# A change to a kernel

A Trainium2 kernel in raw Bass. Each change is traced through the code before it is run; then its result is given, and at the end why.

## The inputs

From the reference program:

~~~python
D_MODEL = 1024
BATCH = 1
SEQ = 256
DEPTH = 2
CHUNK = 64
Q_BLOCK = 128
HEAD_DIM = 64
ROPE_DIM = HEAD_DIM // 4
ROPE_THETA = 500000.0
RMS_EPS = 1e-6
A_HEADS = D_MODEL // (2 * HEAD_DIM)
A_WIDTH = A_HEADS * HEAD_DIM
B_HEADS = D_MODEL // (4 * HEAD_DIM)
B_QK_WIDTH = B_HEADS * 2 * HEAD_DIM
B_VDIM = 2 * HEAD_DIM
B_WIDTH = B_HEADS * B_VDIM
C_WIDTH = D_MODEL // 2
CONV_W = 3
D_HEADS = D_MODEL // (2 * HEAD_DIM)
D_WIDTH = D_HEADS * HEAD_DIM
D_LEFT_CHUNKS = 8
D_BAND = (D_LEFT_CHUNKS + 1) * CHUNK
REL_CLIP = 128
X_HEADS = 4
X_HEAD_DIM = D_MODEL // X_HEADS
N_MEM = 256
D_FF = 2816
N_EVEN = (DEPTH + 1) // 2
N_ODD = DEPTH // 2
EVEN_SIZES = (A_WIDTH, A_WIDTH, A_WIDTH, A_HEADS, B_QK_WIDTH, B_QK_WIDTH, B_WIDTH)
ODD_SIZES = (C_WIDTH, C_WIDTH, C_WIDTH, D_WIDTH, D_WIDTH, D_WIDTH)
EVEN_IN = 3 * A_WIDTH + A_HEADS + 2 * B_QK_WIDTH + B_WIDTH
ODD_IN = 3 * C_WIDTH + 3 * D_WIDTH
EVEN_MIX = A_WIDTH + B_WIDTH
ODD_MIX = C_WIDTH + D_WIDTH
DEPTH_2 = 1
def setup_inputs(seed=0):
    out = dict(first_inputs(seed))
    for name, value in second_inputs(seed + 1).items():
        if name != "x":
            out[name + "_2"] = value
    return out
def setup_inputs(seed=0):
    import zlib
    import numpy as np
    out = dict(_drawn_inputs(seed))
    spreads = {}
    factors = {'odd_qk_gains': 8.0,
     'x_qk_gains': 5.368,
     'norm_mix_2': 8.0,
     'sinks_2': 40.457,
     'lam_re_2': 64.0,
     'lam_im_2': 52.568,
     'log_step_2': 60.296,
     'b_re_2': 64.0,
     'b_im_2': 64.0,
     'c_re_2': 64.0,
     'c_im_2': 64.0,
     'norm_ffn_2': 3.965,
     'norm_final_2': 7.986}
    for name, (base, spread) in spreads.items():
        noise = np.random.default_rng([zlib.crc32(name.encode()), seed]).standard_normal(out[name].shape)
        drawn = base * np.exp(spread * noise) if base else spread * noise
        out[name] = jnp.asarray(drawn.astype(out[name].dtype))
    for name, factor in factors.items():
        out[name] = (out[name] * factor).astype(out[name].dtype)
    return out
~~~

## The kernel

This version passes the check below. Parts that the changes do not touch are left out, as marked.

~~~python
import math
from contextlib import ExitStack
import numpy as np
import concourse.bass as bass
from concourse import mybir
F32 = mybir.dt.float32
F32R = mybir.dt.float32r
I32 = mybir.dt.int32
ALU = mybir.AluOpType
ACT = mybir.ActivationFunctionType
AX = mybir.AxisListType.X
P = 128
# ... lines 13 to 18 left out
SLOT = 1024
NRAW = 4
NSPLIT = 3
# ... lines 22 to 32 left out
CONST_N = 904 + 128
# ... lines 34 to 57 left out
    def take(self):
        out, self.free = self.free, []
        return out
    def put(self, *toks):
        self.free += toks
# ... lines 63 to 66 left out
    def next(self):
        b = self.bufs[self.n % len(self.bufs)]
        self.n += 1
        return b
class Queue:
    def __init__(self, eng, sem):
        self.eng, self.sem, self.count, self.seen = eng, sem, 0, {}
    def wait(self, toks):
# ... lines 75 to 84 left out
    def op(self, fn, after=(), inc=True):
        self.wait(after)
        ins = fn(self.eng)
        if not inc:
            return None
        self.count += 1
        ins.then_inc(self.sem, 1)
        return (self.sem, self.count)
    def last(self):
        return (self.sem, self.count) if self.count else None
# ... lines 95 to 97 left out
def build_in(nc, D, ctx, plan):
    def sb(name, shape, dt=F32):
        return ctx.enter_context(nc.sbuf_tensor(name, shape, dt))
# ... lines 101 to 106 left out
    sp = Queue(nc.sync, newsem("s_sp"))
    dsem = {}
    def dma(q, out, in_, name, after=()):
        if name not in dsem:
            dsem[name] = [newsem("d_" + name), 0]
        d = dsem[name]
        d[1] += 16
        q.wait(after)
        q.eng.dma_start(out, in_).then_inc(d[0], 16)
        return (d[0], d[1])
    def snapshot():
        return [q.last() for q in (pe, act, dve, pool)]
    raw = [sb(f"raw{i}", [P, SLOT]) for i in range(NRAW)]
# ... lines 120 to 122 left out
    hT = [sb(f"hT{i}", [P, 8, 256], F32R) for i in range(2)]
# ... lines 124 to 126 left out
    S_rot = Rot([R1[:, 512 * i:512 * i + 512] for i in range(4)])
# ... lines 128 to 130 left out
    R2 = sb("R2", [P, 4096])
    xkT = R2[:, 0:2048].rearrange("p (k t) -> p k t", k=8)
    xv = R2[:, 2048:4096].rearrange("p (t n) -> p t n", t=2)
    vsb = sb("vsb", [P, 2, 512])
    O = sb("O", [P, 2, 1024])
    M = sb("M", [P, 2, 1024])
    cumT = M[0:8, 0, 512:1024].rearrange("p (a n) -> p a n", a=2)
    biasA = sb("biasA", [P, 8, 256])
    biasB = sb("biasB", [P, 8, 256])
    gates = [xkT.rearrange("p k t -> p (k t)").rearrange("p (t n) -> p t n", t=2), xv, O[:, :, :]]
    fs_rot = Rot([biasA[:, 2 * i:2 * i + 2, :].rearrange("p a b -> p (a b)") for i in range(4)])
    fa_rot = Rot([biasB[:, 2 * i:2 * i + 2, :].rearrange("p a b -> p (a b)") for i in range(4)])
    sqj_rot = Rot([sb(f"sqj{i}", [P, 512])[:, :] for i in range(2)])
    cst = sb("cst", [P, CONST_N])
    gcol = sb("gcol", [P, 112])
    rows = sb("rows", [112, P])
    st = sb("st", [P, 1700])
    evg = sb("evg", [P, 4, 64])
    odg = sb("odg", [P, 2, 64])
# ... lines 150 to 156 stand in the diff
    ssr = R1[0:16, 2304:2688].rearrange("p (a n) -> p a n", a=3)
    lsr = R1[0:16, 2688:2690]
    rope = sb("rope", [P, 2, 2, 8])
    rtmp_rot = Rot([sb(f"rtmp{i}", [P, 4, 8, 8])[:, :, :, :] for i in range(1)])
# ... lines 161 to 167 stand in the diff
    pq = [M[:, :, :].rearrange("p r (j n) -> p r j n", j=4), pq0[1]]
    spill = nc.dram_tensor("phases", (4, P, 2048), F32, kind="Internal").ap()
    tabs = M[:, 0, :].rearrange("p (a j n) -> p a j n", a=2, j=4)
    uT = vsb[:, :, :].rearrange("p a n -> p (a n)").rearrange("p (k t) -> p k t", k=4)
    banks = [Buf(ctx.enter_context(nc.psum_tensor(f"b{i}", [P, 512], F32))) for i in range(8)]
    gpair = [(banks[0], banks[1]), (banks[2], banks[3])]
    gcount = [0]
    tb = [banks[4], banks[5], banks[6]]
    tcount = [0]
# ... lines 177 to 183 stand in the diff
        assert stn[0] <= 1700, stn
        return st[:, stn[0] - n:stn[0]]
    ident = cst[:, 0:128]
    tri = cst[:, 128:256]
    ones = cst[:, 256:384]
    maskc = cst[:, 384:640]
    maskb = cst[:, 640:896]
    inv8 = cst[:, 896:904]
    flip = cst[:, 904:1032]
    def sel(h, n):
        return cst[0:8, h:h + 1].to_broadcast([8, n])
    def v(d):
# ... lines 196 to 202 stand in the diff
            dma(sp, rows[88:96, :], v("norm_ffn_2").rearrange("l (k p) -> (l k) p", p=P), "rows"),
            dma(sp, rows[96:108, :], v("odd_conv_w").rearrange("o w (k p) -> (o w k) p", p=P), "rows"),
            dma(sp, rows[108:112, :], v("d_skip_2").rearrange("l (k p) -> (l k) p", p=P), "rows")][-1]
    tsm = [dma(pool, evg[:, :, :].rearrange("p a b -> p (a b)"), bc_rows(v("even_qk_gains"), 256), "sm"),
# ... lines 207 to 213 stand in the diff
           dma(pool, ssr[:, 1, :], v("lam_im_2").rearrange("l (j a) p -> (l j) (a p)", a=2), "sm"),
           dma(pool, lsr[:, :], v("log_step_2").rearrange("l (j a) -> (l j) a", a=2), "sm")][-1]
    tz = pool.op(lambda e: e.memset(BL[:, :, :, :], 0.0))
    for ri, nm in enumerate(("b_re_2", "b_im_2")):
        src = v(nm).rearrange("l (j a) p h -> a p (l j) h", a=2)
        for a in range(2):
            tbl = dma(pool, BL[64 * a:64 * a + 64, ri, :, 16 * a:16 * a + 16], src[a], "bl", [tz])
# ... lines 221 to 225 left out
    def advance(upto):
        if plan is None:
            return
        while stage["split"] < min(upto + 1, len(plan)):
            j = stage["split"]
            while stage["loaded"] < min(j + NRAW, len(plan)):
                i = stage["loaded"]
                stage["loaded"] += 1
                name, l, k0, nk, pieces = plan[i]
# ... lines 235 to 252 left out
    def piece(name, l, k0, nk, pieces):
        j = stage["used"]
        stage["used"] += 1
        entry = (name, l, k0, nk, tuple(pieces))
        order.append(entry)
        if plan is not None:
            assert plan[j] == entry, (plan[j], entry)
        advance(j + NSPLIT - 1)
        n = nk * sum(w for _, w in pieces)
        hi, lo = (a[j % NSPLIT][:, 0:n].rearrange("p (k n) -> p k n", k=nk) for a in (whi, wlo))
        return hi, lo, splittok.get(j, []), j
    def release(j, tok):
        spfree[j % NSPLIT] = tok
    def per_piece(width):
        return SLOT // width
    def products(bank_ap, a, b, start, stop, after, inc, skip=False):
        (ah, al), (bh, bl) = a, b
        pe.op(lambda e: e.matmul(bank_ap, ah, bh, start=start, stop=False, skip_group_check=skip), after, inc=False)
        pe.op(lambda e: e.matmul(bank_ap, ah, bl, start=False, stop=False, skip_group_check=skip), inc=False)
        return pe.op(lambda e: e.matmul(bank_ap, al, bh, start=False, stop=stop, skip_group_check=skip), inc=inc)
# ... lines 273 to 278 stand in the diff
                return got
# ... lines 280 to 286 stand in the diff
            hi, lo, tok, j = piece(W[0], W[1], k0, nk, pieces)
            if k0 and middle:
                middle()
                middle = None
            for kk in range(nk):
                kt = k0 + kk
# ... lines 293 to 299 stand in the diff
            release(j, r)
# ... lines 301 to 307 stand in the diff
            nk = min(per_piece(width), KT - k0)
            hi, lo, tok, j = piece(W[0], W[1], k0, nk, pieces)
            for kk in range(nk):
                kt = k0 + kk
# ... lines 312 to 318 stand in the diff
                        done[m // 2] = r
            release(j, r)
        return pair, done
    def rsqrt(src, n, after):
        y, t = stat(n), stat(n)
        yi, ti = y.bitcast(I32), t.bitcast(I32)
        r = dve.op(lambda e: e.tensor_scalar(ti, src.bitcast(I32), 1, None, ALU.logical_shift_right), after)
        r = dve.op(lambda e: e.tensor_scalar(yi, ti, -1.0, 1597463007.0, ALU.mult, ALU.add), [r])
        for _ in range(3):
            r = dve.op(lambda e: e.tensor_tensor(t, y, y, ALU.mult), [r])
            r = dve.op(lambda e: e.scalar_tensor_tensor(out=t, in0=t, scalar=-0.5, in1=src, op0=ALU.mult,
                                                        op1=ALU.mult), [r])
            r = dve.op(lambda e: e.scalar_tensor_tensor(out=y, in0=t, scalar=1.5, in1=y, op0=ALU.add,
                                                        op1=ALU.mult), [r])
        return y, r
    def rstd(ss, n, count, after):
        ms = stat(n)
# ... lines 336 to 348 stand in the diff
            r = dve.op(lambda e: e.tensor_copy(hi, src), list(after) + list(free))
# ... lines 350 to 390 stand in the diff
        if pick == "act" or (pick is None and evac_n[0] % 2):
            return act.op(lambda e: e.activation(dst, src, ACT.Copy), after)
        return dve.op(lambda e: e.tensor_copy(dst, src), after)
    def add_x(bank, t, n0, scale, tok):
        r = dve.op(lambda e: e.scalar_tensor_tensor(out=x[:, t, n0:n0 + 512], in0=bank.ap[:, :], scalar=scale,
                                                    in1=x[:, t, n0:n0 + 512], op0=ALU.mult, op1=ALU.add), [tok])
        bank.put(r)
        return r
    def both(T, k0=0):
        return lambda kt, t: tuple(a[:, k0 + kt, t * P:(t + 1) * P] for a in T)
# ... lines 401 to 415 stand in the diff
        nch = F // (P * per)
        acc = banks[0:4]
        pair = (banks[4], banks[5])
        accfree = [b.take() for b in acc]
        aTfree = [oTb.take(), []]
        aTfree[1] = list(aTfree[0])
        tcnt = [0]
        made = {}
        def turn(c, toks, bufs):
            def go():
                out = []
                for g in range(per // 2):
                    b = banks[6 + tcnt[0] % 2]
                    tcnt[0] += 1
                    fb = b.take()
                    for i in range(2):
                        for t in range(2):
                            jj = 2 * g + i
# ... lines 434 to 462 left out
        fin = [None] * 4
        middle = None
        for c in range(nch):
            pcs = [(256 * c, 256), (F + 256 * c, 256)] if gated else [(512 * c, 512)]
            _, done = gemm(both(hT), 8, (names[0], l), pcs, hr, pair, middle)
            toks, bufs = [], []
            for t in range(2):
# ... lines 470 to 478 left out
                pair[t].put(r)
                s.put(r)
                toks.append(r)
                bufs.append(a)
# ... lines 483 to 496 stand in the diff
    pending = []
    late = []
    def finish_late():
        while late:
            f, into = late.pop(0)
# ... lines 502 to 519 left out
    def head_prep(bank, tok, nh, hd, gain, dst, k0, t, rope_on=False, dstfree=()):
# ... lines 521 to 523 left out
        ss = stat(nh)
# ... lines 525 to 527 left out
        r = dve.op(lambda e: e.tensor_tensor(n3, bank.ap[:, 0:w].rearrange("p (h d) -> p h d", h=nh),
                                             rs.unsqueeze(2).to_broadcast([P, nh, hd]), ALU.mult), [r])
        bank.put(r)
        r = pool.op(lambda e: e.tensor_tensor(n3, n3, gain.unsqueeze(1).to_broadcast([P, nh, hd]), ALU.mult),
                    [r, tsm])
        if rope_on:
            tmp = rtmp_rot.next()
            ft = tmp.take()
            q = tmp.ap
# ... lines 537 to 543 stand in the diff
            tmp.put(r)
        nt = w // P
        def finish():
            b = nextbank()
            fb = b.take()
            for i in range(nt):
                r2 = pe.op(lambda e, i=i: e.transpose(b.ap[:, i * P:(i + 1) * P], sq.ap[:, i * P:(i + 1) * P], ident),
                           [r, tgc] + fb, inc=(i == nt - 1))
            r3 = evac(dst[:, k0:k0 + nt, t * P:(t + 1) * P], b.ap[:, 0:nt * P].rearrange("p (k n) -> p k n", k=nt),
# ... lines 553 to 557 left out
    def softmax_group(s, nh, nk, tok, sink=None):
        s3 = s.ap[:, 0:nh * nk].rearrange("p (h k) -> p h k", h=nh)
        nm, sm = stat(nh), stat(nh)
# ... lines 561 to 578 left out
        fb = b.take()
# ... lines 580 to 662 left out
    def transpose_out(src_cols, k0, toks, oT_free):
        out = []
        for g in range(2):
# ... lines 666 to 673 left out
            hi, lo = flat(oT, k0 + 2 * g, 2)
# ... lines 675 to 679 left out
    tg = {}
    b0 = nextbank()
    r = pe.op(lambda e: e.transpose(b0.ap[:, 0:112], rows[:, :], cst[0:112, 0:112]), [tcst, trow])
    tgc = dve.op(lambda e: e.tensor_copy(gcol[:, :], b0.ap[:, 0:112]), [r])
    b0.put(tgc)
    def trig_prep():
        r = dve.op(lambda e: e.tensor_copy(posf[:, :], posr[:, :]), [tsm])
        r0 = dve.op(lambda e: e.tensor_copy(ssr[:, 2, :].rearrange("p (a n) -> p a n", a=2),
                                            lsr[:, :].unsqueeze(2).to_broadcast([16, 2, 64])), [tsm])
        b = nextbank()
        fb = b.take()
        pe.op(lambda e: e.transpose(b.ap[:, 0:2], posf[:, :], cst[0:2, 0:2]), [r, tcst] + fb, inc=False)
        for i in range(3):
            r = pe.op(lambda e, i=i: e.transpose(b.ap[:, 16 + 16 * i:32 + 16 * i], ssr[:, i, :], cst[0:16, 0:16]),
                      [r0], inc=(i == 2))
        ang = stat(32)
        raw = stat(64)
        r = dve.op(lambda e: e.tensor_copy(raw[:, :], b.ap[:, 0:64]), [r])
        b.put(r)
        rdt = act.op(lambda e: e.activation(SM[:, 0, :], raw[:, 48:64], ACT.Exp), [r])
        lr, li = raw[:, 16:32], raw[:, 32:48]
        for t in range(2):
            r = dve.op(lambda e, t=t: e.tensor_scalar(ang[:, 8 * t:8 * t + 8], inv8, raw[:, t:t + 1], None, ALU.mult),
                       [r])
        r = dve.op(lambda e: e.tensor_tensor(ang[:, 16:32], li, SM[:, 0, :], ALU.mult), [r, rdt])
        k, kh, kl, pk = stat(32), stat(32), stat(32), pieces_of_two_pi()
        r = dve.op(lambda e: e.tensor_scalar(k, ang, 1.0 / TWO_PI, MAGIC, ALU.mult, ALU.add), [r])
        r = dve.op(lambda e: e.tensor_scalar(k, k, MAGIC, None, ALU.subtract), [r])
        r = dve.op(lambda e: e.tensor_scalar(kh, k, 1.0 / 2048, MAGIC, ALU.mult, ALU.add), [r])
        r = dve.op(lambda e: e.tensor_scalar(kh, kh, MAGIC, 2048.0, ALU.subtract, ALU.mult), [r])
        r = dve.op(lambda e: e.tensor_tensor(kl, k, kh, ALU.subtract), [r])
        for kk, pp in ((kh, pk[0]), (kl, pk[0]), (kh, pk[1]), (kl, pk[1]), (kh, pk[2]), (kl, pk[2]), (k, pk[3])):
# ... lines 712 to 715 left out
        na = stat(32)
        r2 = dve.op(lambda e: e.tensor_scalar(na, ang, -1.0, None, ALU.mult), [r])
        r2 = dve.op(lambda e: e.tensor_tensor(na, na, ang, ALU.min), [r2])
        r2 = dve.op(lambda e: e.tensor_scalar(na, na, math.pi / 2, None, ALU.add), [r2])
        sn, cs = stat(32), stat(32)
        r1 = act.op(lambda e: e.activation(sn, ang, ACT.Sin), [r])
        r2 = act.op(lambda e: e.activation(cs, na, ACT.Sin), [r2])
        r = dve.op(lambda e: e.tensor_copy(rope[:, 0, :, :].rearrange("p a b -> p (a b)"), cs[:, 0:16]), [r2])
        tro = dve.op(lambda e: e.tensor_copy(rope[:, 1, :, :].rearrange("p a b -> p (a b)"), sn[:, 0:16]), [r1])
# ... lines 725 to 728 left out
        rm = act.op(lambda e: e.activation(SM[:, 1, :], w[0], ACT.Exp), [r])
        def tt(o, a, b_, op, after):
            return dve.op(lambda e: e.tensor_tensor(o, a, b_, op), after)
# ... lines 732 to 734 left out
        tt(w[2], lr, lr, ALU.mult, [])
        r = tt(w[3], li, li, ALU.mult, [])
        r = tt(w[2], w[2], w[3], ALU.add, [r])
        rd = dve.op(lambda e: e.reciprocal(w[2], w[2]), [r])
        r = tt(w[3], w[0], lr, ALU.mult, [rd])
        r = tt(w[4], w[1], li, ALU.mult, [])
        r = tt(w[3], w[3], w[4], ALU.add, [r])
        r = tt(SM[:, 4, :], w[3], w[2], ALU.mult, [r])
        r = tt(w[4], w[1], lr, ALU.mult, [r])
# ... lines 744 to 758 stand in the diff
            for J in range(4):
                r2 = pe.op(lambda e, b=b, ri=ri, J=J: e.transpose(
                    b.ap[:, J * P:(J + 1) * P], BL[:, ri, 4 * J:4 * J + 4, :].rearrange("p j h -> p (j h)"), ident),
                    [r] + fb, inc=(J == 3))
            tbt = dve.op(lambda e, b=b, ri=ri: e.tensor_copy(BT[:, ri, :, :].rearrange("p J c -> p (J c)"), b.ap[:, :]),
# ... lines 764 to 771 stand in the diff
    def phase_table(J):
        t = pq0[J % 2]
        r = [pool.op(lambda e: e.tensor_copy(t[:, ri, :, 0:1], SM[:, 2 + ri, 4 * J:4 * J + 4].unsqueeze(2)),
                     [tg["sm"], spilled.get(J - 2)]) for ri in range(2)]
        n = 1
        while n < 256:
            c, s = t[:, 0, :, 0:n], t[:, 1, :, 0:n]
            cw = t[:, 0, :, n - 1:n].to_broadcast([P, 4, n])
            sw = t[:, 1, :, n - 1:n].to_broadcast([P, 4, n])
            u1, u2 = tabs[:, 0, :, 0:n], tabs[:, 1, :, 0:n]
            for out, (a, b_), op in ((0, (cw, sw), ALU.subtract), (1, (sw, cw), ALU.add)):
                ra = pool.op(lambda e: e.tensor_tensor(u1, c, a, ALU.mult), r)
# ... lines 784 to 787 left out
        spilled[J] = dma(pool, spill[J], early[J % 2].rearrange("p k t -> p (k t)"), f"spill{J}", [ro])
    def load_table(J):
        src = spill[J].rearrange("p (r n) -> p r n", r=2)
        dst = M[:, :, :] if J % 2 == 0 else kT.rearrange("p (r j) n -> p r (j n)", r=2)
        ptab[J] = dma(pool, dst, src, f"tab{J % 2}", pqb[J % 2].take() + [spilled[J]])
    def mem_load():
        fr = xnb.take()
# ... lines 795 to 801 stand in the diff
    def cross_kv_fillers(l):
        W = ("x_w_kv", l)
        xg_r = []
        out = {"k": [], "v": []}
        xkfree = xkv.take()
        txg = dma(pool, xg[:, :, :].rearrange("p a b -> p (a b)"), bc_rows(v("x_qk_gains")[l], 512), "xg", xgfree[:])
# ... lines 808 to 826 left out
        fillers.extend([chunk(c) for c in range(4)])
        return out, KG
    xgfree = []
    def cross_attention(xready, l, kvout, KG):
        hr = norm_T(x, xready, (5 * l + 2) * 8, hTb)
# ... lines 832 to 842 left out
        ready = qr + kvout["k"]
# ... lines 844 to 880 left out
        outr = []
# ... lines 882 to 886 left out
        toks, pl = project_x(both(oT), 8, ("x_w_o", l), outr, 1.0)
        oTb.put(pl)
        return toks
    def even_mixer(xready):
        hr = norm_T(x, xready, 8, hTb)
        snap = snapshot() + R1free
        W = ("even_w_in", 0)
        lhs = both(hT)
        qr, vr = [], []
        def chunk_qk(c0, gi, dst, rope_on, acc, dfree):
            pair, done = gemm(lhs, 8, W, [(c0, 512)], hr)
# ... lines 898 to 929 stand in the diff
                per = 512 // nk
                for h0 in range(0, 8, per):
                    b = nextbank()
                    fb = b.take()
                    for i in range(per):
                        h = h0 + i
                        pe.op(lambda e, b=b, i=i, h=h, nk=nk: e.matmul(
                            b.ap[:, i * nk:(i + 1) * nk], sel(h, P), cumT[:, 1, 0:nk], start=True, stop=False),
# ... lines 938 to 953 left out
        pair, done = gemm(lhs, 8, W, [(1024, 512)], hr)
# ... lines 955 to 960 left out
        R = {}
# ... lines 962 to 991 left out
        outr = transpose_out(0, 0, ot, oTf)
# ... lines 993 to 1003 left out
        fin = []
# ... lines 1005 to 1069 left out
        toks, pl = project_x(both(oT), 8, ("even_w_out", 0), outr, 1.0)
# ... lines 1071 to 1073 left out
    vfree = Buf(None)
    mem_read = []
    def odd_mixer(xready):
        hr = norm_T(x, xready, (5 + 1) * 8, hTb)
        snap = snapshot()
        W = ("odd_w_in", 0)
        lhs = both(hT)
# ... lines 1081 to 1096 left out
        for n, (c0, dst) in enumerate(((1536, qT), (2048, kT))):
# ... lines 1098 to 1100 left out
        pair, done = gemm(lhs, 8, W, [(2560, 512)], hr)
# ... lines 1102 to 1109 left out
        R = {}
        uc = biasB
        def f_conv(which, c0):
            def start():
# ... lines 1114 to 1116 left out
                def consume():
# ... lines 1118 to 1143 left out
                    else:
                        R["o"] = []
                        for m in range(2):
# ... lines 1147 to 1150 left out
                            hi, lo = flat(oT, 2 * m, 2)
# ... lines 1152 to 1155 left out
        fillers.extend([f_conv("c", 512), f_conv("h", 1024), f_conv("b", 0)])
        kvout, KG = cross_kv_fillers(1)
        q_at = lambda h, t: qT[64 * (h % 2):64 * (h % 2) + 64, h // 2, t * P:(t + 1) * P]
        k_at = lambda h, nk: kT[64 * (h % 2):64 * (h % 2) + 64, h // 2, 0:nk]
        def bias_at(heads, t):
            return biasA[:, heads[0]:heads[-1] + 1:2, 256 - P * (t + 1):256], tbias
        ot = head_attention(q_at, k_at, lambda h, kt: vsb[:, kt, 64 * h:64 * h + 64], qr, vr, bias_at, snap, 512)
# ... lines 1163 to 1169 stand in the diff
    def second_mixer(xready):
        hr = norm_T(x, xready, 80, hTb)
        snap = snapshot()
        W = ("w_in_2", 0)
        lhs = both(hT)
        rhs = lambda kt: tuple(a[:, kt, :] for a in hT)
        tal = [dma(pool, (biasA, biasB)[i][:, :, :], v("alibi")[i], f"al{i}", snap) for i in range(2)]
        tzc = [pool.op(lambda e: e.memset(CL[ri], 0.0), snap) for ri in range(2)][-1]
        for ri, nm in enumerate(("c_re_2", "c_im_2")):
            src = v(nm).rearrange("l (J g) h p -> g h (l J) p", g=8)
# ... lines 1180 to 1220 left out
        pair, done = gemm_T(rhs, 8, W, [(768, 512)], hr)
# ... lines 1222 to 1245 left out
        slices.extend(f_gate(c) for c in range(4))
# ... lines 1247 to 1277 left out
        slices.extend(f_gate(c) for c in (4, 5))
# ... lines 1279 to 1290 left out
                b.put(*snap2)
        crbuf = [Buf(CR[:, i]) for i in range(2)]
        tcr = {}
        def project_of(J):
            buf = crbuf[J % 2]
            fc = buf.take()
            for ri in range(2):
                b = nextbank()
                r = pe.op(lambda e: e.transpose(b.ap[:, 0:P], CL[ri][:, J, :], ident), [tcl] + b.take())
                dst = bass.AP(buf.ap.tensor, buf.ap.offset + 512 * ri, [[2048, P], [160, 4], [1, 32]])
                r = dve.op(lambda e: e.tensor_scalar(dst, b.ap[:, 0:P].rearrange("p (j c) -> p j c", j=4),
                                                     -1.0 if ri else 1.0, None, ALU.mult), [r, tzr] + fc)
                b.put(r)
            tcr[J] = r
# ... lines 1305 to 1317 stand in the diff
            T1, T2 = T.ap[:, 0], T.ap[:, 1]
            dve.op(lambda e: e.tensor_tensor(T1, b3, c, ALU.mult), [r, ptab[J]] + T.take())
            r = dve.op(lambda e: e.tensor_tensor(T2, b3, s, ALU.mult))
            b.put(r)
            r1 = pool.op(lambda e: e.tensor_tensor(X.ap[:, 0, :], T1[:, 0, :], T2[:, 1, :], ALU.add), [r] + X.take())
            r2 = pool.op(lambda e: e.tensor_tensor(X.ap[:, 1, :], T1[:, 1, :], T2[:, 0, :], ALU.subtract), [r])
            return T, X, (r1, r2)
        def turn_forth(J, jj, T, X, rx):
# ... lines 1326 to 1338 left out
            r1 = pool.op(lambda e: e.tensor_tensor(X.ap[:, 0, :], T1[:, 0, :], T2[:, 1, :], ALU.subtract), [r])
# ... lines 1340 to 1342 left out
        def project(J, jj, X, rh):
            fy = ob.take() if jj == 0 else []
            for ri in range(2):
                r = pe.op(lambda e: e.matmul(
                    ob.ap[:, 0:256], crbuf[J % 2].ap[:, ri, P * jj:P * jj + P], X.ap[:, ri, :],
                    start=(jj == 0 and ri == 0), stop=(jj == 3 and ri == 1)), rh + [tcr[J]] + fy, inc=(ri == 1))
            X.put(r)
            if jj < 3:
                return
            crbuf[J % 2].put(r)
            r = dve.op(lambda e: e.scalar_tensor_tensor(
                out=zin[:, J, :], in0=uT[:, J, :], scalar=gcol[:, 108 + J:109 + J], in1=ob.ap[:, 0:256], op0=ALU.mult,
                op1=ALU.add), [r] + snap2)
            ob.put(r)
            rz.append(r)
            if J + 2 < 4:
# ... lines 1359 to 1373 stand in the diff
        drain_fill()
        fh = hTb.take()
        for J in range(4):
            rz2[J] = halves(hT[0][:, J, :], hT[1][:, J, :], zin[:, J, :], [rz2[J]], fh)
        gated(both(oT), 4, ("w_o_swa_2", 0), outa, 0)
# ... lines 1379 to 1402 left out
        outr = []
        fo = oTb.take()
        for c in range(2):
            for g in range(2):
                b = nextbank()
                fb = b.take()
                for i in range(2):
                    for t in range(2):
                        col = 512 * c + (2 * g + i) * P
                        r = pe.op(lambda e, i=i, t=t, col=col, b=b: e.transpose(
                            b.ap[:, (2 * i + t) * P:(2 * i + t + 1) * P], M[:, t, col:col + P], ident),
                            [mtok[(c, t)]] + fb, inc=(i == 1 and t == 1))
                k0 = 4 * c + 2 * g
                hi, lo = flat(oT, k0, 2)
                r2 = halves(hi, lo, b.ap[:, :], [r], fo)
                b.put(r2)
                outr.append(r2)
        toks, pl = project_x(both(oT), 8, ("w_out_2", 0), outr, 1.0)
# ... lines 1421 to 1440 stand in the diff
    tok = ffn(tok, (5 + 4) * 8, 1, ("ffn2_w_in", "ffn2_w_out"), 2816, True, 0.5)
    tok = second_mixer(tok)
    tok = ffn(tok, 88, 0, ("w_ff1_2", "w_ff2_2"), 4096, False, 1.0)
    fsn = snapshot()
    tgf = dma(pool, M[:, 0, :], bc_rows(v("norm_final_2"), 1024), "gf", fsn)
    r, tr = row_rstd(x, tok)
    ends = []
# ... lines 1448 to 1454 stand in the diff
    return order
NAMES = ['x', 'mem', 'positions', 'ln_gains', 'ffn1_w_in', 'ffn1_w_out', 'ffn2_w_in', 'ffn2_w_out', 'even_w_in',
         'even_f_bias', 'even_qk_gains', 'even_lambda', 'even_subln_gain', 'even_w_out', 'odd_w_in', 'odd_conv_w',
         'odd_qk_gains', 'odd_rel_bias', 'odd_w_out', 'x_w_q', 'x_w_kv', 'x_qk_gains', 'x_w_o', 'norm_mix_2', 'w_in_2',
# ... lines 1459 to 1482 left out
    _, plan = program(None)
    nc, _ = program(plan)
    r = run(nc, [arrays], core_ids=[0])
    return np.asarray(r.results[0]["out"])
~~~

## The check

Each version is built for the chip and then run in the instruction-level simulator with its race detector on. The run must end, and the outputs must be finite and agree with the reference within bounds. A version can fail by a data race, a semaphore race, a deadlock, NaN or inf, wrong values, a read of memory that it has not written, or a refusal by the build. The simulator fills memory that was never written with NaN and refuses most reads of bytes that still belong to an earlier tile.

## Change 1, to the kernel above

~~~diff
--- before.py
+++ after.py
@@ -150,7 +150,7 @@
     xg = sb("xg", [P, 2, 256])
     sublng = sb("sublng", [P, 128])
     lamp = sb("lamp", [P, 4, 64])
-    fbias = sb("fbias", [P, 8])
+    fbias = sb("fbias", [8, 1])
     sinkb = sb("sinkb", [P, 8])
     posr = R1[0:2, 2048:2176].bitcast(I32)
     posf = R1[0:2, 2176:2304]
@@ -161,7 +161,7 @@
     SM = sb("SM", [P, 8, 16])
     BT = sb("BT", [P, 2, 4, 128])
     CR = biasA[:, :, :].rearrange("p (c r a) n -> p c r (a n)", c=2, r=2)
-    BL = biasB[:, 0:4, :].rearrange("p a (b h) -> p (a b) h", h=32).rearrange("p (r j) h -> p r j h", r=2)
+    BL = R2[:, 0:1024].rearrange("p (r j h) -> p r j h", r=2, h=32)
     CL = [b.ap.rearrange("p (j n) -> p j n", j=4) for b in sqj_rot.bufs]
     early = [qT, kT]
     pq0 = [a.rearrange("p (r j) n -> p r j n", r=2) for a in early]
@@ -177,7 +177,7 @@
     ob = banks[7]
     def nextbank():
         tcount[0] += 1
-        return tb[(tcount[0] - 1) % 3]
+        return tb[(tcount[0] - 1) % len(tb)]
     stn = [0]
     def stat(n):
         stn[0] += n
@@ -196,7 +196,7 @@
         return D[d]
     def bc_rows(ap1d, n):
         return bass.AP(ap1d.tensor, ap1d.offset, [[0, P], [1, n]])
-    tx = [dma(sp, x[:, t, :], v("x").rearrange("b (t p) d -> t p (b d)", p=P)[t], f"x{t}") for t in range(2)]
+    tx = [[dma(sp, x[:, t, :], v("x").rearrange("b (t p) d -> t p (b d)", p=P)[t], f"x{t}")] * 2 for t in range(2)]
     tcst = dma(sp, cst[:, :], v("consts"), "cst")
     trow = [dma(sp, rows[0:80, :], v("ln_gains").rearrange("l j (k p) -> (l j k) p", p=P), "rows"),
             dma(sp, rows[80:88, :], v("norm_mix_2").rearrange("l (k p) -> (l k) p", p=P), "rows"),
@@ -207,7 +207,7 @@
            dma(pool, odg[:, :, :].rearrange("p a b -> p (a b)"), bc_rows(v("odd_qk_gains"), 128), "sm"),
            dma(pool, sublng[:, :], bc_rows(v("even_subln_gain"), 128), "sm"),
            dma(pool, lamp[:, :, :].rearrange("p a b -> p (a b)"), bc_rows(v("even_lambda"), 256), "sm"),
-           dma(pool, fbias[:, :], bc_rows(v("even_f_bias"), 8), "sm"),
+           dma(pool, fbias[:, :], v("even_f_bias").rearrange("a b -> b a"), "sm"),
            dma(pool, sinkb[:, :], bc_rows(v("sinks_2"), 8), "sm"),
            dma(pool, posr[:, :], v("positions").rearrange("b (t p) -> (b t) p", p=P), "sm"),
            dma(pool, ssr[:, 0, :], v("lam_re_2").rearrange("l (j a) p -> (l j) (a p)", a=2), "sm"),
@@ -273,6 +273,8 @@
     def nextpair():
         gcount[0] += 1
         return gpair[(gcount[0] - 1) % 2]
+    def at(ready, kt, KT):
+        return [ready[kt * len(ready) // KT]]
     def gemm(*args):
         for got in gemm_steps(*args):
             if got:
@@ -280,7 +282,7 @@
     def gemm_steps(lhs, KT, W, pieces, lhs_ready, pair=None, middle=None):
         pair = pair or nextpair()
         width = sum(w for _, w in pieces)
-        first = list(lhs_ready) + pair[0].take() + pair[1].take()
+        first = pair[0].take() + pair[1].take()
         done = [None, None]
         for k0 in range(0, KT, per_piece(max(width, 256))):
             nk = min(per_piece(max(width, 256)), KT - k0)
@@ -293,7 +295,7 @@
                 for t in range(2):
                     last = kt == KT - 1 or (kk == nk - 1 and t == 1)
                     r = products(pair[t].ap[:, 0:width], lhs(kt, t), (hi[:, kk, :], lo[:, kk, :]), kt == 0,
-                                 kt == KT - 1, tok + first, last)
+                                 kt == KT - 1, tok + first + at(lhs_ready, kt, KT), last)
                     first = []
                     if kt == KT - 1:
                         done[t] = r
@@ -301,7 +303,7 @@
             yield (pair, done) if k0 + nk == KT else None
     def gemm_T(rhs, KT, W, pieces, rhs_ready, mtiles=4):
         pair = nextpair()
-        first = list(rhs_ready) + pair[0].take() + pair[1].take()
+        first = pair[0].take() + pair[1].take()
         done = [None, None]
         width = sum(w for _, w in pieces)
         for k0 in range(0, KT, per_piece(width)):
@@ -312,7 +314,7 @@
                 for m in range(mtiles):
                     cs = slice(P * m, P * m + P)
                     r = products(pair[m // 2].ap[:, 256 * (m % 2):256 * (m % 2) + 256], (hi[:, kk, cs], lo[:, kk, cs]),
-                                 rhs(kt), kt == 0 and m % 2 == 0, kt == KT - 1, tok + first,
+                                 rhs(kt), kt == 0 and m % 2 == 0, kt == KT - 1, tok + first + at(rhs_ready, kt, KT),
                                  kt == KT - 1 or (kk == nk - 1 and m == mtiles - 1), True)
                     first = []
                     if kt == KT - 1:
@@ -336,13 +338,33 @@
         r = dve.op(lambda e: e.tensor_scalar(ms, ss, 1.0 / count, 1e-6, ALU.mult, ALU.add), after)
         return rsqrt(ms, n, [r])
     def row_rstd(src, ready):
-        ss = stat(2)
+        ss = stat(4).rearrange("p (t n) -> p t n", t=2)
+        ms = stat(2)
+        fx = xnb.take()
         ra = []
         for t in range(2):
-            r = act.op(lambda e, t=t: e.activation(O[:, t, :], src[:, t, :], ACT.Square, accum_out=ss[:, t:t + 1]),
-                       [ready[t]] + xnb.take())
-            ra.append(r)
-        return rstd(ss, 2, 1024, ra)
+            for n in range(2):
+                cs = slice(512 * n, 512 * n + 512)
+                ra.append(act.op(lambda e: e.activation(O[:, t, cs], src[:, t, cs], ACT.Square,
+                                                        accum_out=ss[:, t, n:n + 1]), [ready[t][n]] + fx))
+        y, u, h = stat(2), stat(2), stat(2)
+        yi, ui = y.bitcast(I32), u.bitcast(I32)
+        r = dve.op(lambda e: e.tensor_tensor(ms, ss[:, :, 0], ss[:, :, 1], ALU.add), ra)
+        r = dve.op(lambda e: e.tensor_scalar(ms, ms, 1.0 / 1024, 1e-6, ALU.mult, ALU.add), [r])
+        rh = dve.op(lambda e: e.tensor_scalar(h, ms, -0.5, None, ALU.mult), [r])
+        r = dve.op(lambda e: e.tensor_scalar(ui, ms.bitcast(I32), 1, None, ALU.logical_shift_right), [r])
+        r = dve.op(lambda e: e.tensor_scalar(yi, ui, -1.0, 1597463007.0, ALU.mult, ALU.add), [r])
+        r = [[r, rh]] * 2
+        for _ in range(3):
+            for t in range(2):
+                yt, ut = y[:, t:t + 1], u[:, t:t + 1]
+                r[t] = [dve.op(lambda e: e.scalar_tensor_tensor(out=ut, in0=yt, scalar=h[:, t:t + 1], in1=yt,
+                                                                op0=ALU.mult, op1=ALU.mult), r[t])]
+            for t in range(2):
+                yt, ut = y[:, t:t + 1], u[:, t:t + 1]
+                r[t] = [dve.op(lambda e: e.scalar_tensor_tensor(out=yt, in0=ut, scalar=1.5, in1=yt, op0=ALU.add,
+                                                                op1=ALU.mult), r[t])]
+        return y, r
     xnb = Buf(O)
     def halves(hi, lo, src, after, free=(), turn=0):
         if turn:
@@ -350,41 +372,37 @@
         else:
             r = act.op(lambda e: e.activation(hi, src, ACT.Copy), list(after) + list(free))
         return dve.op(lambda e: e.tensor_tensor(lo, src, hi.bitcast(F32), ALU.subtract), [r] + list(free))
-    def norm_T(src, ready, g0, dst):
-        r, tr = row_rstd(src, ready)
-        fr = []
-        tn = [dve.op(lambda e: e.tensor_scalar(O[:, 0, :], src[:, 0, :], r[:, 0:1], None, ALU.mult), [tr] + fr),
-              act.op(lambda e: e.activation(O[:, 1, :], src[:, 1, :], ACT.Copy, scale=r[:, 1:2]), [tr] + fr)]
+    def norm_rows(src, ready):
+        y, r = row_rstd(src, ready)
+        return [dve.op(lambda e: e.tensor_scalar(O[:, 0, :], src[:, 0, :], y[:, 0:1], None, ALU.mult), r[0]),
+                act.op(lambda e: e.activation(O[:, 1, :], src[:, 1, :], ACT.Copy, scale=y[:, 1:2]), r[1])]
+    def norm_turn(tn, g0, dst):
         fd = dst.take()
         out = []
-        for t in range(2):
-            for g in range(2):
-                b = nextbank()
-                fb = b.take()
-                for i in range(4):
-                    kt = 4 * g + i
-                    r2 = pe.op(lambda e, b=b, i=i, kt=kt, t=t: e.transpose(
-                        b.ap[:, i * P:(i + 1) * P], O[:, t, kt * P:(kt + 1) * P], ident), [tn[t], tgc] + fb,
-                        inc=(i == 3))
-                s = S_rot.next()
-                fs = s.take()
-                s3 = s.ap.rearrange("p (k n) -> p k n", k=4)
-                if t == 0:
-                    r3 = dve.op(lambda e: e.tensor_tensor(
-                        s3, b.ap[:, :].rearrange("p (k n) -> p k n", k=4),
-                        gcol[:, g0 + 4 * g:g0 + 4 * g + 4].unsqueeze(2).to_broadcast([P, 4, P]), ALU.mult), [r2] + fs)
-                else:
-                    for i in range(4):
-                        kt = 4 * g + i
-                        r3 = act.op(lambda e: e.activation(s3[:, i, :], b.ap[:, i * P:(i + 1) * P], ACT.Copy,
-                                                           scale=gcol[:, g0 + kt:g0 + kt + 1]), [r2] + fs)
-                b.put(r3)
-                hi, lo = (dst.ap[n][:, 4 * g:4 * g + 4, t * P:(t + 1) * P] for n in range(2))
-                r3 = halves(hi, lo, s3, [r3], fd, t)
-                s.put(r3)
-                out.append(r3)
-        xnb.put(r2)
+        for g in range(4):
+            b = nextbank()
+            fb = b.take()
+            for i in range(2):
+                for t in range(2):
+                    kt = 2 * g + i
+                    r = pe.op(lambda e: e.transpose(b.ap[:, (2 * i + t) * P:(2 * i + t + 1) * P],
+                                                    O[:, t, kt * P:(kt + 1) * P], ident), [tn[t], tgc] + fb,
+                              inc=(i == 1 and t == 1))
+            kts = [2 * g, 2 * g + 1]
+            gain = [gcol[:, g0 + kt:g0 + kt + 1] for kt in kts]
+            src = [b.ap[:, 256 * i:256 * i + 256] for i in range(2)]
+            hi, lo = ([a[:, kt, :] for kt in kts] for a in dst.ap)
+            for i in range(2):
+                rh = act.op(lambda e: e.activation(hi[i], src[i], ACT.Copy, scale=gain[i]), [r] + fd)
+            for i in range(2):
+                out.append(dve.op(lambda e: e.scalar_tensor_tensor(out=lo[i], in0=src[i], scalar=gain[i],
+                                                                   in1=hi[i].bitcast(F32), op0=ALU.mult,
+                                                                   op1=ALU.subtract), [rh] + fd))
+            b.put(out[-1])
+        xnb.put(r)
         return out
+    def norm_T(src, ready, g0, dst):
+        return norm_turn(norm_rows(src, ready), g0, dst)
     evac_n = [0]
     def evac(dst, src, after, pick=None):
         evac_n[0] += 1
@@ -401,15 +419,15 @@
     def flat(T, k0, n):
         return [a[:, k0:k0 + n, :].rearrange("p k t -> p (k t)") for a in T]
     def project_x(lhs, KT, W, ready, scale):
-        toks = [None, None]
+        toks = [[None] * 2 for _ in range(2)]
         for c in range(2):
             pair, done = gemm(lhs, KT, W, [(512 * c, 512)], ready)
             for t in range(2):
-                toks[t] = add_x(pair[t], t, 512 * c, scale, done[t])
+                toks[t][c] = add_x(pair[t], t, 512 * c, scale, done[t])
         return toks, pe.last()
     hTb = Buf(hT)
     oTb = Buf(oT)
-    def ffn(xready, g0, l, names, F, gated, scale):
+    def ffn(xready, g0, l, names, F, gated, scale, between={}):
         hr = norm_T(x, xready, g0, hTb)
         snap = snapshot()
         per = 2 if gated else 4
@@ -483,14 +501,18 @@
             if c:
                 output(c - 1)
             middle = turn(c, toks, bufs)
+            if c in between:
+                tb[:] = banks[6:8]
+                between[c]()
+                tb[:] = banks[4:7]
         hTb.put(pe.last())
         middle()
         output(nch - 1)
         oTb.put(pe.last())
-        toks = [None, None]
+        toks = [[None] * 2 for _ in range(2)]
         for t in range(2):
             for n in range(2):
-                toks[t] = add_x(acc[2 * t + n], t, 512 * n, scale, fin[2 * t + n])
+                toks[t][n] = add_x(acc[2 * t + n], t, 512 * n, scale, fin[2 * t + n])
         return toks
     fillers = []
     slices = []
@@ -537,7 +559,7 @@
             x1, x2 = n3[:, :, 0:8], n3[:, :, 8:16]
             cb = rope[:, 0, t, :].unsqueeze(1).to_broadcast([P, nh, 8])
             sb_ = rope[:, 1, t, :].unsqueeze(1).to_broadcast([P, nh, 8])
-            rr = [dve.op(lambda e, i=i, a=a, b=b: e.tensor_tensor(q[:, i, :, :], a, b, ALU.mult), [r, trope] + ft)
+            rr = [dve.op(lambda e, i=i, a=a, b=b: e.tensor_tensor(q[:, i, :, :], a, b, ALU.mult), [r, tg["rope"]] + ft)
                   for i, (a, b) in enumerate(((x1, cb), (x2, sb_), (x2, cb), (x1, sb_)))][-1]
             dve.op(lambda e: e.tensor_tensor(x1, q[:, 0, :, :], q[:, 1, :, :], ALU.subtract), [rr])
             r = dve.op(lambda e: e.tensor_tensor(x2, q[:, 2, :, :], q[:, 3, :, :], ALU.add), [rr])
@@ -744,15 +766,22 @@
         r = tt(w[5], w[0], li, ALU.mult, [])
         r = tt(w[4], w[4], w[5], ALU.subtract, [r])
         tf = tt(SM[:, 5, :], w[4], w[2], ALU.mult, [r])
+        tg["sm"] = tf
+        return tro
+    def input_matrices():
+        tf = tg["sm"]
+        def tt(o, a, b_, op, after):
+            return dve.op(lambda e: e.tensor_tensor(o, a, b_, op), after)
         fre = SM[:, 4, :].unsqueeze(2).to_broadcast([P, 16, 32])
         fim = SM[:, 5, :].unsqueeze(2).to_broadcast([P, 16, 32])
-        tA, tB, tC, tD = (biasA[:, 2 * i:2 * i + 2, :].rearrange("p a (b h) -> p (a b) h", h=32) for i in range(4))
+        tA, tB, tC, tD = (R2[:, 1024 + 512 * i:1536 + 512 * i].rearrange("p (j h) -> p j h", h=32) for i in range(4))
         tt(tA, BL[:, 0, :, :], fre, ALU.mult, [tf, tbl])
         tt(tB, BL[:, 1, :, :], fim, ALU.mult, [])
         tt(tC, BL[:, 1, :, :], fre, ALU.mult, [])
         r = tt(tD, BL[:, 0, :, :], fim, ALU.mult, [])
         tt(BL[:, 0, :, :], tA, tB, ALU.subtract, [r])
-        r = tt(BL[:, 1, :, :], tC, tD, ALU.add, [r])
+        return tt(BL[:, 1, :, :], tC, tD, ALU.add, [r])
+    def input_turn(r):
         for ri in range(2):
             b = nextbank()
             fb = b.take()
@@ -764,8 +793,7 @@
                          [r2])
             b.put(tbt)
         tg["bt"] = tbt
-        tg["sm"] = tf
-        return tro
+        xkv.put(tbt)
     pqb = [Buf(p) for p in pq]
     ptab = {}
     spilled = {}
@@ -795,7 +823,7 @@
         tm = [dma(pool, M[:, t, :], v("mem").rearrange("b (t p) d -> t p (b d)", p=P)[t], "mem", fr + mfree[:])
               for t in range(2)]
         xnb.put(*fr)
-        return [tm[-1], tm[-1]]
+        return [[tm[-1]] * 2] * 2
     mfree = []
     mTb = Buf(mT)
     xkv = Buf(None)
@@ -898,32 +926,26 @@
             def consume():
                 return [head_prep(pair[t], done[t], 8, 64, evg[:, gi, :], dst, 0, t, rope_on, dfree) for t in range(2)]
             return consume
-        pair, done = gemm(lhs, 8, W, [(1536, 8)], hr)
-        fz, fn_, lf = [], [], []
-        for t in range(2):
-            z, na, mn = stat(8), stat(8), stat(8)
-            r = dve.op(lambda e, t=t, z=z: e.tensor_tensor(z, pair[t].ap[:, 0:8], fbias[:, :], ALU.add), [done[t], tsm])
-            pair[t].put(r)
-            r = dve.op(lambda e, z=z, na=na: e.tensor_scalar(na, z, -1.0, None, ALU.mult), [r])
-            r = dve.op(lambda e, z=z, na=na: e.tensor_tensor(na, na, z, ALU.min), [r])
-            rm = dve.op(lambda e, z=z, mn=mn: e.tensor_scalar(mn, z, 0.0, None, ALU.min))
-            r = act.op(lambda e, na=na: e.activation(na, na, ACT.Exp), [r])
-            fz.append((na, mn, r, rm))
-        for t in range(2):
-            na, mn, r, rm = fz[t]
-            r = act.op(lambda e, na=na: e.activation(na, na, ACT.Ln, bias=1.0), [r])
-            lg = stat(8)
-            r = dve.op(lambda e, na=na, mn=mn, lg=lg: e.tensor_tensor(lg, mn, na, ALU.subtract), [r, rm])
-            lf.append((lg, r))
+        b = nextbank()
+        fb = b.take()
+        for k0 in range(0, 8, 4):
+            hi, lo, tok, j = piece(W[0], W[1], k0, 4, [(1536, 8)])
+            for kk in range(4):
+                r = products(b.ap[0:8, 0:256], (hi[:, kk, :], lo[:, kk, :]), tuple(a[:, k0 + kk, :] for a in hT),
+                             k0 + kk == 0, k0 + kk == 7, tok + fb + [hr[k0 + kk]], kk == 3)
+            release(j, r)
+        z, na = (M[0:8, 1, 512 + 256 * i:768 + 256 * i] for i in range(2))
+        r = dve.op(lambda e: e.tensor_scalar(z, b.ap[0:8, 0:256], fbias[:, :], None, ALU.add), [r, tsm] + mem_read)
+        b.put(r)
+        r = dve.op(lambda e: e.scalar_tensor_tensor(out=na, in0=z, scalar=-1.0, in1=z, op0=ALU.mult, op1=ALU.min), [r])
+        rm = dve.op(lambda e: e.tensor_scalar(z, z, 0.0, None, ALU.min), [r])
+        r = act.op(lambda e: e.activation(na, na, ACT.Exp), [r])
+        r = act.op(lambda e: e.activation(na, na, ACT.Ln, bias=1.0), [r])
+        r = dve.op(lambda e: e.tensor_tensor(z, z, na, ALU.subtract), [r, rm])
+        r = dve.op(lambda e: e.tensor_tensor_scan(cumT[:, 0, :], cst[0:8, 256:257].to_broadcast([8, 256]), z, 0.0,
+                                                  ALU.mult, ALU.add), [r])
+        r1 = dve.op(lambda e: e.tensor_scalar(cumT[:, 1, :], cumT[:, 0, :], -1.0, None, ALU.mult), [r])
         def logf_sums():
-            b = nextbank()
-            fb = b.take()
-            pe.op(lambda e: e.matmul(b.ap[0:8, 0:256], lf[0][0], cst[:, 128:384], start=True, stop=False),
-                  [lf[0][1], lf[1][1]] + fb, inc=False)
-            r = pe.op(lambda e: e.matmul(b.ap[0:8, 128:256], lf[1][0], tri, start=False, stop=True))
-            r1 = dve.op(lambda e: e.tensor_copy(cumT[:, 0, :], b.ap[0:8, 0:256]), [r] + mem_read)
-            r1 = dve.op(lambda e: e.tensor_scalar(cumT[:, 1, :], b.ap[0:8, 0:256], -1.0, None, ALU.mult), [r])
-            b.put(r1)
             tb_ = []
             for t in range(2):
                 nk = P * (t + 1)
@@ -1163,7 +1185,7 @@
         outr = transpose_out(512, 4, ot, oTf)
         vfree.put(pe.last())
         drain_fill()
-        outr += R["o"]
+        outr = R["o"] + outr
         toks, pl = project_x(both(oT), 8, ("odd_w_out", 0), outr, 1.0)
         oTb.put(pl)
         return toks, kvout, KG
@@ -1305,13 +1327,15 @@
         def phases(J, jj):
             tab = pqb[J % 2].ap
             return [tab[:, n, jj, :].unsqueeze(1).to_broadcast([P, 2, 256]) for n in range(2)]
-        def turn_back(J, jj):
+        def drive(J, jj):
             b = nextbank()
             fb = b.take()
             for ri in range(2):
                 r = pe.op(lambda e: e.matmul(
                     b.ap[:, 256 * ri:256 * ri + 256], BT[32 * jj:32 * jj + 32, ri, J, :],
                     uT[32 * jj:32 * jj + 32, J, :], start=True, stop=True), ru + [tg["bt"]] + fb, inc=(ri == 1))
+            return b, r
+        def turn_back(J, jj, b, r):
             c, s = phases(J, jj)
             b3 = b.ap[:, :].rearrange("p (a t) -> p a t", a=2)
             T, X = T_rot.next(), H_rot.next()
@@ -1359,15 +1383,17 @@
                 project_of(J + 2)
         project_of(0)
         project_of(1)
-        back, forth = {}, {}
+        driven, back, forth = {0: drive(0, 0)}, {}, {}
         for k in range(18):
-            if k >= 2:
-                project(*divmod(k - 2, 4), *forth.pop(k - 2))
+            if k + 1 < 16:
+                driven[k + 1] = drive(*divmod(k + 1, 4))
             if k < 16:
-                back[k] = turn_back(*divmod(k, 4))
+                back[k] = turn_back(*divmod(k, 4), *driven.pop(k))
             fill()
             if 1 <= k < 17:
                 forth[k - 1] = turn_forth(*divmod(k - 1, 4), *back.pop(k - 1))
+            if k >= 2:
+                project(*divmod(k - 2, 4), *forth.pop(k - 2))
         rz2 = []
         for J in range(4):
             rz2.append(act.op(lambda e, J=J: e.activation(zin[:, J, :], zin[:, J, :], ACT.Gelu_apprx_tanh), [rz[J]]))
@@ -1421,20 +1447,26 @@
         oTb.put(pl)
         return toks
     mready = []
-    tm = mem_load()
-    mready[:] = norm_T(M, tm, 3 * 8, mTb)
-    mfree.append(pe.last())
-    trope = trig_prep()
-    tok = ffn(tx, 0, 0, ("ffn1_w_in", "ffn1_w_out"), 2816, True, 0.5)
+    made = {}
+    def mem_rows():
+        made["rows"] = norm_rows(M, made["mem"])
+    def mem_turn(l):
+        mready[:] = norm_turn(made["rows"], (5 * l + 3) * 8, mTb)
+        mfree.append(pe.last())
+    def angles():
+        tg["rope"] = trig_prep()
+        made["in"] = input_matrices()
+    made["mem"] = mem_load()
+    tok = ffn(tx, 0, 0, ("ffn1_w_in", "ffn1_w_out"), 2816, True, 0.5,
+              {1: angles, 2: lambda: input_turn(made["in"]), 3: mem_rows, 4: lambda: mem_turn(0)})
     for J in range(4):
         phase_table(J)
     mem_read.append(spilled[3])
     R1free = [spilled[2], spilled[3]]
     tok, kvout, KG = even_mixer(tok)
     tok = cross_attention(tok, 0, kvout, KG)
-    tm = mem_load()
-    mready[:] = norm_T(M, tm, (5 + 3) * 8, mTb)
-    tok = ffn(tok, 4 * 8, 0, ("ffn2_w_in", "ffn2_w_out"), 2816, True, 0.5)
+    made["mem"] = mem_load()
+    tok = ffn(tok, 4 * 8, 0, ("ffn2_w_in", "ffn2_w_out"), 2816, True, 0.5, {2: mem_rows, 3: lambda: mem_turn(1)})
     tok = ffn(tok, 5 * 8, 1, ("ffn1_w_in", "ffn1_w_out"), 2816, True, 0.5)
     tok, kvout, KG = odd_mixer(tok)
     tok = cross_attention(tok, 1, kvout, KG)
@@ -1448,7 +1480,7 @@
     for t in range(2):
         rr = dve.op(lambda e, t=t: e.scalar_tensor_tensor(out=O[:, t, :], in0=x[:, t, :], scalar=r[:, t:t + 1],
                                                           in1=M[:, 0, :], op0=ALU.mult, op1=ALU.mult),
-                    [tr, tgf] + fsn)
+                    [tr[t], tgf] + fsn)
         ends.append(dma(sp, v("out").rearrange("b (t p) d -> t p (b d)", p=P)[t], O[:, t, :], f"out{t}", [rr]))
     sp.wait(ends)
     sp.wait(list(spilled.values()))
~~~

### Trace

1. The hunks in order.
 - `fbias` becomes [8,1]. `BL` moves from `biasB` to R2[0:1024].
 - `nextbank` takes the modulus `len(tb)`. `tx` becomes per-column pairs. The `fbias` DMA becomes a column.
 - `at(...)` makes `gemm`/`gemm_T` wait per k-tile.
 - `row_rstd` has four Square ops and a split Newton chain. `norm_T` splits into `norm_rows`/`norm_turn`.
 - `project_x` and `ffn` return nested tokens. `ffn` gets `between`, with `tb[:]` switched to banks 6 and 7.
 - `trope` becomes `tg["rope"]`. `input_matrices`/`input_turn` are split off, with temporaries in R2[1024:3072].
 - `mem_load` returns nested tokens.
 - The even mixer's log-gate runs transposed, in one bank plus M[0:8,1,512:1024], with a scan.
 - The odd mixer's `outr` is reordered.
 - The second mixer splits `drive` from `turn_back`, prefetches one ahead, and moves `project` to the end of the trip.
 - The main order is rearranged, and the final op waits on `tr[t]`.

2. `fbias`: `even_f_bias` is (1,8) and the rearrange gives (8,1). The tile is used as a scalar pointer beside `b.ap[0:8, 0:256]`, so partitions 0 to 7 agree. `tsm` covers the DMA.

3. `BL`: 2*16*32 = 1024 columns, as sliced. The temporaries run 1024+512i, ending at 3072 of 4096. Could a cross K/V write meet them? `input_turn` ends with `xkv.put(tbt)`, and `cross_kv_fillers` begins with `xkfree = xkv.take()`. `tbt` follows the transposes, which follow all the DVE reads. The use of `xkfree` is left out. `tt(tA, ..., [tf, tbl])` covers memset and DMAs, because each DMA waited on `tz`.

4. Does `norm_turn` order its bank reads? For g=0, PE writes four 128-column blocks, kt 0 and 1 for t 0 and 1. ACT writes hi[0] and hi[1] after `[r] + fd`. DVE then waits for the last `rh`, so ACT and DVE never read the bank together. `b.put(out[-1])` is behind both. `out` has 8 tokens in kt order. For kt=5, `at` gives index 5*8//8 = 5, from g=2, i=1. PE, having waited on DVE, is also behind ACT's hi. Closed.

5. The Newton chain: `h` = -0.5*ms, u = y*h*y, y = (u+1.5)*y, which is the old formula. The first step for each t waits on `[r, rh]`, and later ones on their own column's token. The Square junk in O is written before `norm_rows` rewrites O, since the DVE sum waited on `ra`. Stat columns: 13 calls each grow from 8 to 12, which is +52, while the even mixer drops 2*32 = 64. The total falls below the passing one.

6. Ready lists. In the odd mixer, `R["o"]` writes k 0..3 in two tokens and `transpose_out(512, 4, ...)` writes k 4..7. With R["o"] first, kt=3 gives index 1 and kt=4 gives index 2, which matches. The second mixer's `outr` is ordered k0 = 0, 2, 4, 6, and kt*4//8 = kt//2. The cross and even lists are partly left out.

7. `between`: acc uses banks 0 to 3, the pair is 4 and 5, and `turn` uses 6 or 7. The callbacks use 6 and 7, and each printed take is followed by a put before the callback ends. `tb[:] = banks[4:7]` restores three banks. M is now read at chunk 3, after `tg["sm"]` was set at chunk 1, while `phase_table` waits on `tg["sm"]` before writing `tabs` in M. Whether Pool is held later depends on the weight-split lines, which are left out.

8. Log-gate: two pieces of 4 k-tiles, start at 0 and stop at 7, output [8,256]. z and na fill M row 1, 512:768 and 768:1024. The scan computes 1*state+z, a cumulative sum, then a negated copy. The token `r1` is now the enclosing one, and its use inside `logf_sums` is left out.

9. The final op passes `[tr[t], tgf] + fsn`, where `tr[t]` is itself a one-element list. Whether `Queue.wait` flattens is left out, so this stays open.

10. Second mixer: does `drive`'s bank survive until `turn_back` reads it? `drive` does `b = nextbank(); fb = b.take()` and writes both halves. The put is in `turn_back`, after the DVE reads `T1`, `T2`. The rotation has three banks: the old code indexed `% 3`, and `tb` is again banks 4, 5, 6 here. Ordinary trip k=1, ignoring `fill`: drive(2) takes the next bank while drive(1)'s is pending, and `turn_back(1)` then frees that one. No repeat follows.

11. Trip k=5:
 - drive(6) takes bank X, and its free list is now empty.
 - turn_back(5) frees another bank.
 - The last call is `project(*divmod(3, 4), ...)`, that is J=0, jj=3. It passes the `jj < 3` return, and since 0+2 < 4 it runs `project_of(2)`.
 - `project_of` runs ri = 0, 1, each with `nextbank()`, taking X+1 and X+2.
 
 Trip k=6 begins with drive(7). Its `nextbank()` is X+3, the same as X modulo 3. `take()` returns [], because drive(6)'s bank has not been put. The matmuls wait only on `ru + [tg["bt"]]`. `turn_back(6)`, which reads X on DVE, is issued afterwards.

12. Can something else hold PE back? PE's preceding instructions are `project(3)` and the two transposes, which wait on X buffers and DVE evacuations issued earlier than turn_back(6). None waits on turn_back(6)'s reads of X. If `fill()` calls `nextbank` m times, there are m+3 allocations between drive(6)'s take and turn_back(6)'s put. One still lands on X, merely earlier. The same recurs at k=9 with `project_of(3)`. In the old code `turn_back` took, wrote, read and put in one call, so no bank was pending.

13. A PE write and a DVE read of one bank and the same quadrants are thus unordered. The Trainium skill's PSUM page says such overlapping accesses raise a collision and that the hardware does not arbitrate. The values of drive(6) would also be lost, but the missing order is what the race detector meets, on every schedule. Steps 7 to 9 are only possibilities over lines left out. The forecast is a data race on the PSUM bank reused by drive(7).

Verdict before the run: it fails with a data race (chance of passing: 4 in 100).

### Result

The version read memory that it had not written, or went out of bounds.

~~~text
RuntimeError: Attempt to read data for psum tensor b7 (id: 8) accessed memory that's partially uninitialized
~~~

## Trying a fix

The message names `b7`, that is `banks[7]`, partly unwritten when read. `trig_prep` writes columns 0:2 and 16:64 of its bank but copies `b.ap[:, 0:64]`; 2:16 are never written. Before `ffn`, one `nextbank` call made `b0`; `norm_turn` makes four. With `tb[:] = banks[6:8]` at chunk 1, `angles` makes the sixth, index 5 % 2 = 1: bank 7. Only `turn(0)` has run, on bank 6. The old order used a bank that the memory norm had filled. The copy must cover written columns only, on any bank; the printed readers of `raw` need no others. Steps 10 to 12 found a separate fault: `project_of` rotates `nextbank` onto the bank of a pending `drive`. Marking such banks held keeps the prefetch, with at most two of three held.

~~~diff
--- before.py
+++ after.py
@@ -174,8 +174,11 @@
     gcount = [0]
     tb = [banks[4], banks[5], banks[6]]
+    held = []
     tcount = [0]
     ob = banks[7]
     def nextbank():
         tcount[0] += 1
+        while tb[(tcount[0] - 1) % len(tb)] in held:
+            tcount[0] += 1
         return tb[(tcount[0] - 1) % len(tb)]
     stn = [0]
@@ -717,5 +720,6 @@
         ang = stat(32)
         raw = stat(64)
-        r = dve.op(lambda e: e.tensor_copy(raw[:, :], b.ap[:, 0:64]), [r])
+        r = dve.op(lambda e: e.tensor_copy(raw[:, 0:2], b.ap[:, 0:2]), [r])
+        r = dve.op(lambda e: e.tensor_copy(raw[:, 16:64], b.ap[:, 16:64]), [r])
         b.put(r)
         rdt = act.op(lambda e: e.activation(SM[:, 0, :], raw[:, 48:64], ACT.Exp), [r])
@@ -1330,4 +1334,5 @@
         def drive(J, jj):
             b = nextbank()
+            held.append(b)
             fb = b.take()
             for ri in range(2):
@@ -1344,4 +1349,5 @@
             r = dve.op(lambda e: e.tensor_tensor(T2, b3, s, ALU.mult))
             b.put(r)
+            held.remove(b)
             r1 = pool.op(lambda e: e.tensor_tensor(X.ap[:, 0, :], T1[:, 0, :], T2[:, 1, :], ALU.add), [r] + X.take())
             r2 = pool.op(lambda e: e.tensor_tensor(X.ap[:, 1, :], T1[:, 1, :], T2[:, 0, :], ALU.subtract), [r])
~~~

The two copies read exactly the written columns, and the second waits on the first, so later tokens cover both. No space is added. A held bank cannot be reused before its reads are issued and its put is made. The main risk is `H_rot`, whose length is left out: with `project` last, three X buffers are live across `turn_back`, where two used to do. A two-buffer rotation would race there. A slice that keeps several banks is a smaller risk. Chance of passing: 60 in 100.

The patched version failed with a data race.

~~~text
RaceCondition: Single-core race (core 0)
WRITE(M) without proper synchronization with prior op WRITE(M) that updates d_mem to 16, but this WRITE only waited on d_mem >= 0. The prior op is SDMA packets on SWDGE queue 0 (qPoolDynamic) engines 0,1,2,3,4,5,6,7,8,9,10,11,12,13,14,15 (#14 on engine 0).
Prior Instruction I-78 :  PL DMACopy out=[dt.float32@M_set:[[2048, 128], [1, 1024]]] in=[dt.float32@in_mem_set:[[1024, 128], [1, 1024]]] queue=qPoolDynamic mode=Copy oob_is_err=True cce_op=AluOpType.bypass single_packet=False ant_dge_precooked=False  update:S[d_mem]+=16
Current Instruction I-2133 :  PL TensorTensor wait:S[s_pool]>=3 out=[dt.float32@M_set:[[2048, 128], [128, 4]]] in=[dt.float32@R1_set+4096:[[8192, 128], [256, 4]], dt.float32@R1_set+4096:[[8192, 128], [256, 4]]] op=AluOpType.mult  update:S[s_pool]++1
~~~

### A second try, on top of the first

The first fault is gone: the `b7` read no longer appears, and another fault it hid now shows. Prior I-78 is the `mem_load` DMA into `M` (d_mem to 16). Current I-2133 is a Pool multiply of `phase_table` into `tabs`, which is `M[:, 0, :]`; it waits only on s_pool >= 3. Its root wait `tg["sm"]` is now set at chunk 1, while `mem_rows` reads `M` at chunk 3; formerly the memory norm came first. Pool must wait for `made["rows"]`: both operations follow the Squares, which waited for the full load. Later writers through `mem_read` inherit it. A like slip is likely in the second mixer: with `project` last, three `H_rot` buffers are live, where two were. If the left-out rotation has two, Pool overwrites unread data. `project` therefore goes before `turn_back`, still after the prefetching `drive`.

~~~diff
--- before.py
+++ after.py
@@ -805,5 +805,5 @@
         t = pq0[J % 2]
         r = [pool.op(lambda e: e.tensor_copy(t[:, ri, :, 0:1], SM[:, 2 + ri, 4 * J:4 * J + 4].unsqueeze(2)),
-                     [tg["sm"], spilled.get(J - 2)]) for ri in range(2)]
+                     [tg["sm"], spilled.get(J - 2)] + made["rows"]) for ri in range(2)]
         n = 1
         while n < 256:
@@ -1394,4 +1394,6 @@
             if k + 1 < 16:
                 driven[k + 1] = drive(*divmod(k + 1, 4))
+            if k >= 2:
+                project(*divmod(k - 2, 4), *forth.pop(k - 2))
             if k < 16:
                 back[k] = turn_back(*divmod(k, 4), *driven.pop(k))
@@ -1399,6 +1401,4 @@
             if 1 <= k < 17:
                 forth[k - 1] = turn_forth(*divmod(k - 1, 4), *back.pop(k - 1))
-            if k >= 2:
-                project(*divmod(k - 2, 4), *forth.pop(k - 2))
         rz2 = []
         for J in range(4):
~~~

Pool now waits for both normalising reads of `M`, issued inside the finished `ffn`, so no cycle arises. The reads themselves followed both loads. Moving `project` restores its old place against `turn_back`; two banks are then held, leaving one, which `project_of` frees on each turn. What remains is the risk that another reordered buffer, such as `mT` or the space under left-out temporaries, hides a further race. Chance of passing: 66 in 100.

The patched version passed the check.

The run confirms that the four repairs together pass (the two copies, `held`, the wait on `made["rows"]` and the move of `project`); it was not made on a chip. The copies and the wait on `made["rows"]` cure the two reported faults. That wait also holds the copies into `t`, which touch no `M`, so a wait at the first `u1` write would be enough. Moving `project` takes back a part of the change on a guess at `H_rot`, left out. Neither that move nor `held` was tested alone.

## Why change 1 failed

The first stop is decided by the checker's rule on unwritten reads. In the passing kernel the same read stood: the sixth `nextbank` call gave 5 % 3 = 2, bank 6, which the memory `norm_T` had filled over all 512 columns. The printed uses take only raw columns 0, 1 and 16 to 63, so on a chip stale numbers would be copied and ignored. The PSUM page of the Trainium skill describes leftover contents, not an error. For this fault only the checker objects.

Before the change the printed order protected `M`: the memory `norm_T` preceded `trig_prep`, so `tg["sm"]` came from a DVE operation issued behind that norm. DVE there had waited for the Squares and hence for the load. This fault is real on a chip too: Pool could overwrite `M[:, 0, :]` before the memory norm reads it, or before its load lands.

The trace in hindsight. Step 7 stopped short twice. Its sentence "each printed take is followed by a put before the callback ends" is true, but it covers who owns banks 6 and 7, not which columns were written. It also set the read of `M` at chunk 3 beside the wait on `tg["sm"]`, then left the matter to the weight-split lines. The second run shows that no left-out wait ordered Pool behind the load.

Steps 10 to 13 describe a separate fault, much later in the program. The recount agrees on the reuse of the bank of drive(6), but no run shows it: the first run stopped earlier, and both later versions contain `held`. In the patched version `held` excludes it. Step 13 erred in calling this what the check meets, and in counting step 7 among the "only possibilities": the callback at chunk 1 of the first ffn and `phase_table` both come long before. Step 9's open question is settled by the builds, which accepted the nested list.

To carry over. When a change moves a helper to another PSUM bank or earlier in the program, compare the columns it reads with those it writes itself. Then work out which bank the rotation gives and whether anything filled that bank before. When a token is produced earlier than it was, list what its waiters relied on it to cover, such as the last readers of a shared buffer.
